# A change to a kernel

A Trainium2 kernel in raw Bass. Each change is traced through the code before it is run; then its result is given, and at the end why.

## The inputs

From the reference program:

~~~python
D_MODEL = 1024
BATCH = 1
SEQ = 512
DEPTH = 1
CHUNK = 64
Q_BLOCK = 128
EPS = 1e-6
DN_HEADS = 8
DN_DK = 128
DN_DV = 128
DN_CONV = 4
MLA_HEADS = 8
MLA_NOPE = 128
MLA_ROPE = 64
MLA_DV = 128
MLA_KV_RANK = 256
ROPE_THETA = 10000.0
D_FF = 2816
FFN_CONV = 3
DN_QK = DN_HEADS * DN_DK
DN_V = DN_HEADS * DN_DV
MLA_QD = MLA_HEADS * (MLA_NOPE + MLA_ROPE)
MLA_VD = MLA_HEADS * MLA_DV
IN_SPLITS = (DN_QK, DN_QK, DN_V, DN_V, DN_HEADS, DN_HEADS, MLA_QD, MLA_KV_RANK, MLA_ROPE, D_MODEL, D_MODEL)
D_IN = DN_QK * 2 + DN_V * 2 + DN_HEADS * 2 + MLA_QD + MLA_KV_RANK + MLA_ROPE + 2 * D_MODEL
HEAD_DIM = 64
RWKV_HEADS = 8
RWKV_WIDTH = RWKV_HEADS * HEAD_DIM
ATT_HEADS = 8
ATT_WIDTH = ATT_HEADS * HEAD_DIM
IDX_HEADS = 8
IDX_DIM = 64
DECAY_RANK = 64
AAA_RANK = 64
GATE_RANK = 128
MAX_TOPK = 256
D_FF_2 = ((8 * D_MODEL // 3 + 255) // 256) * 256
NORM_EPS = 1e-6
LNX_EPS = 64e-5
RWKV_COLS = 3 * RWKV_WIDTH + DECAY_RANK + AAA_RANK + GATE_RANK
ATT_COLS = 3 * ATT_WIDTH
def setup_inputs(seed=0):
    out = dict(first_inputs(seed))
    for name, value in second_inputs(seed + 1).items():
        if name != "x":
            out[name + "_2"] = value
    return out
def setup_inputs(seed=0):
    import zlib
    import numpy as np
    out = dict(_drawn_inputs(seed))
    spreads = {}
    factors = {'norm1_w': 7.674,
     'dn_norm_w': 8.0,
     'mla_kv_norm_w': 8.0,
     'mla_w_uk': 2.77,
     'mla_q_norm_w': 8.0,
     'mla_k_norm_w': 8.0,
     'norm2_w': 18.355,
     'ffn_conv_b': 25.565,
     'w_decay_up_2': 70.848,
     'k_k_2': 200.0,
     'k_a_2': 12.707,
     'lnx_g_2': 200.0,
     'lnx_b_2': 200.0,
     'norm1_g_2': 5.786,
     'w0_2': 26.568,
     'r_k_2': 6.86,
     'w_o_att_2': 23.841,
     'norm2_g_2': 64.0}
    for name, (base, spread) in spreads.items():
        noise = np.random.default_rng([zlib.crc32(name.encode()), seed]).standard_normal(out[name].shape)
        drawn = base * np.exp(spread * noise) if base else spread * noise
        out[name] = __import__('jax').numpy.asarray(drawn.astype(out[name].dtype))
    for name, factor in factors.items():
        out[name] = (out[name] * factor).astype(out[name].dtype)
    return out
~~~

## The kernel

This version passes the check below. Parts that the changes do not touch are left out, as marked.

~~~python
from contextlib import ExitStack
from itertools import chain
import numpy as np
import concourse.bass as bass
from concourse import mybir
F32 = mybir.dt.float32
F32R = mybir.dt.float32r
I32 = mybir.dt.int32
ALU = mybir.AluOpType
ACT = mybir.ActivationFunctionType
AX_X = mybir.AxisListType.X
P = 128
S = 512
D = 1024
KD = D // P
# ... lines 16 to 27 left out
LOW = -3e38
PANEL = 2048
SLOTS = 3
# ... lines 31 to 34 left out
class Jobs:
    def __init__(self):
        self.bank_of, self.use_of, self.last = {}, {}, {}
        self.turns, self.uses = {}, [0] * 8
        self.steps, self.open = 0, []
        self.panels, self.release, self.part = {}, [], []
    def begin(self, key, banks):
        n = self.turns.get(banks, 0)
        self.turns[banks] = n + 1
        b = banks[n % len(banks)]
        self.bank_of[key], self.use_of[key] = b, self.uses[b]
        self.uses[b] += 1
        self.open.append(key)
    def end(self, key, part):
        if key is None:
            key = self.open.pop()
        elif key in self.open:
            self.open.remove(key)
        self.steps += 1
        self.last[key] = self.steps
        if part is not None:
            self.last[key + (part,)] = self.steps
    def panel(self, stage, i):
        if (stage, i) not in self.panels:
            self.panels[stage, i] = len(self.panels)
            self.release.append(0)
            self.part.append(0)
        return self.panels[stage, i]
class Counting:
    def wait_ge(self, *wanted):
        pass
# ... lines 66 to 115 left out
ALL_BANKS, CHAIN_BANKS, DENSE_BANKS = tuple(range(8)), tuple(range(6)), (6, 7)
# ... lines 117 to 133 left out
def build(nc, a):
    jobs = Jobs()
    last, panels, panel_release, panel_part = jobs.last, jobs.panels, jobs.release, jobs.part
# ... lines 137 to 140 left out
    with ExitStack() as ctx:
# ... lines 142 to 144 left out
        def sem(name):
            if name not in sems:
                sems[name] = ctx.enter_context(nc.semaphore(name))
            return sems[name]
        with nc.sbuf_tensor("xT", [P, KD, S], F32) as xT:
# ... lines 150 to 153 left out
        with nc.sbuf_tensor("raw", [P, SLOTS, PANEL], F32) as raw:
            pass
        WL = sb("WL", [P, SLOTS, PANEL], F32R)
        with nc.sbuf_tensor("ar", [P, 50, S], F32) as ar:
# ... lines 158 to 163 left out
        modT = sb("modT", [P, 48])
        amp = sb("amp", [P, 2, KD])
# ... lines 166 to 169 left out
        st = sb("st", [P, 64])
# ... lines 171 to 176 left out
        pe_done = sem("pe_done")
        bank_read = [sem(f"bank{b}_read") for b in range(8)]
        panel_in = [sem(f"panel_in{s}") for s in range(SLOTS)]
# ... lines 180 to 183 left out
        def pst(name, i=0):
            return ps[:, bank(name, i), :]
# ... lines 186 to 196 left out
        def filled(eng, name, i=0):
            ahead(eng, name, i)
            eng.wait_ge(pe_done, last[name, i])
        def read(name, i=0):
            return bank_read[bank(name, i)], use(name, i) + 1
        def emptied(eng, name, i=0):
            ahead(eng, name, i)
            eng.wait_ge(*read(name, i))
        def linker(eng, chain):
            n = [0]
            def link(ins, s=None, value=None):
                if s is None:
                    n[0] += 1
                    s, value = chain, n[0]
                ins.then_inc(s, 1)
                eng.wait_ge(s, value)
            return link
        def tile(i):
            if i == EXTRA:
                return extra[:]
            if i >= 50:
                return (wide[:, 0, :], trig[:, 0, :], trig[:, 1, :], wide[:, 3, :])[i - 50]
            return ar[:, i, :]
        def tileR(i):
            return arR[:, i, :]
        def parts_in(high, low):
            return lambda k: (tileR(high[k]), tileR(low[k]))
        def h_mix(k):
            return hH[:, k, :], xL[:, k, :]
        def h_ff(k):
            return hH[:, k, :], tileR(H_LOW + k)
# ... lines 228 to 264 left out
        def spare(i):
            part = ar[:, 48 + i, :] if i < 2 else wide[:, i - 2, :] if i < 6 else trig[:, i - 6, :]
            return part.rearrange("p (h c) -> p h c", c=P)
# ... lines 268 to 283 left out
        def tok(which, t, lo=0, n=8):
            return sm4[:, which, t, lo:lo + n]
        SQUARES, RW_SQUARES = (19, 48), (24, 24)
        RS_K, QR_SQUARE, KSQ = (15, 48, 51, 52), (10, 15, 48, EXTRA), (14, 49, 10, EXTRA)
        KRW_SWAP, QR_SWAP, INDEX_SWAP, AQ_SWAP, AK_SWAP = 14, 44, 7, 12, 35
        Q_LOG, Q_SCALE = 0, 1
        SPLIT_AT = {"ckv": 0, "o_dn": 2, "o_mla": 10, "mix": 18, "y_rw": 26, "o_dsa": 30, "merged": 34}
        def part_ready(which, name, k):
            return sem(f"operand_{which}"), SPLIT_AT[name] + k + 1
# ... lines 293 to 298 stand in the diff
            def begin(name, i=0, banks=ALL_BANKS):
                if counting:
                    jobs.begin((name, i), banks)
                if use(name, i):
                    pe.wait_ge(bank_read[bank(name, i)], use(name, i))
            def end(ins, job=None, part=None):
                if counting:
                    jobs.end(job, part)
                ins.then_inc(pe_done, 1)
            def done_with(stage, i):
                if counting:
                    n = panels[stage, i]
                    panel_release[n] = jobs.steps
                    panel_part[n] = panel_part[n] or jobs.steps
            def panel(stage, i=0, width=256):
                n = jobs.panel(stage, i)
                pe.wait_ge(panel_low, n + 1)
                return [x[:, n % SLOTS, :].rearrange("p (k c) -> p k c", c=width) for x in (WH, WL)]
            def product(out, lhs, rhs, first, final):
                mm(out, lhs[0], rhs[0], start=first, stop=False)
                mm(out, lhs[0], rhs[1], start=False, stop=False)
                return mm(out, lhs[1], rhs[0], start=False, stop=final)
            def project(stage, src, jobs, ready=None, kt=KD, per=2, i0=0, banks=ALL_BANKS):
                for i in range(i0, i0 + jobs):
                    w = panel(stage, i // per, PANEL // kt)
                    begin(stage, i, banks)
                    for k in range(kt):
                        if ready and i == 0:
                            pe.wait_ge(*ready(k))
                        ins = product(pst(stage, i), [x[:, k, (i % per) * P:(i % per + 1) * P] for x in w], src(k), k == 0, k == kt - 1)
                    end(ins)
                    done_with(stage, i // per)
# ... lines 331 to 333 left out
            def project_by_k(jobs, src, ready, kt=KD, per=2):
                ws = [panel(stage, i // per, PANEL // kt) for stage, i in jobs]
                for stage, i in jobs:
                    begin(stage, i)
                def weights(j, k):
                    c = slice((jobs[j][1] % per) * P, (jobs[j][1] % per + 1) * P)
                    return [x[:, k, c] for x in ws[j]]
                last_of = [None] * len(jobs)
                for k in range(kt + 1):
                    if k < kt:
                        pe.wait_ge(*ready("high", k))
                        for j, (stage, i) in enumerate(jobs):
                            high_products(pst(stage, i), weights(j, k), src(k), k == 0)
                    if k:
                        pe.wait_ge(*ready("low", k - 1))
                        for j, (stage, i) in enumerate(jobs):
                            last_of[j] = mm(pst(stage, i), weights(j, k - 1)[0], src(k - 1)[1], start=False, stop=(k == kt))
                for (stage, i), ins in zip(jobs, last_of):
                    end(ins, (stage, i))
                    done_with(stage, i // per)
            def woven(stage, src, count, i0=0):
                for i in range(i0, i0 + count):
                    w = panel(stage, i // 2)
                    begin(stage, i, DENSE_BANKS)
                    for k in range(KD):
                        ins = product(pst(stage, i), [x[:, k, (i % 2) * P:(i % 2 + 1) * P] for x in w], src(k), k == 0, k == KD - 1)
                        if k == KD - 1:
                            end(ins)
                            done_with(stage, i // 2)
# ... lines 363 to 369 left out
            def tokens(x, t):
                return [part[:, t * P:(t + 1) * P] for part in x]
            def column_sums(name, i, squares, waits=(), sel="ones", banks=ALL_BANKS):
                begin(name, i, banks)
                for k, sq in enumerate(squares):
                    if k < len(waits):
                        pe.wait_ge(*waits[k])
                    ins = mm(pst(name, i), sel[k] if isinstance(sel, list) else const(sel), sq,
                             start=(k == 0), stop=(k == len(squares) - 1))
                end(ins)
# ... lines 380 to 382 left out
            def attention(name, units, score, value, smt, ptt, dense):
                n = len(units)
                for u in range(n + 2):
# ... lines 386 to 399 left out
                            begin((name, "turn", i), banks=CHAIN_BANKS)
                            for kt in range(qt + 1):
                                c = slice(kt * P, (kt + 1) * P)
                                ins = turn(pst((name, "turn", i))[:, c], tile(smt[i % 4])[:, c], const("ident"))
                            end(ins)
                    if u >= 2:
                        p, qt = units[u - 2]
                        for j in range(2):
                            emptied(pe, (name, "turn", 2 * (u - 2) + j))
# ... lines 409 to 419 stand in the diff
                        w = panel("down" + sfx, 3 * p + s)
                        nk = min(8, NF - 8 * s)
                        if p == 0:
                            pe.wait_ge(sem("gated_low" + sfx), min(8 * s + 8, NF))
                        for m, i in enumerate(jobs):
                            if s == 0:
                                begin("down" + sfx, i)
                            for k in range(nk):
                                kk = 8 * s + k
                                g = (tileR(G_HIGH + kk), tileR(G_LOW + kk)) if kk < NG else (hH[:, kk - NG, :], tileR(G_REST + kk - NG))
                                ins = product(pst("down" + sfx, i), [x[:, k, m * P:(m + 1) * P] for x in w], g, kk == 0, kk == NF - 1)
                            end(ins, ("down" + sfx, i), s)
                            done_with("down" + sfx, 3 * p + s)
            def block_1():
                def ada_rows(i):
                    pe.wait_ge(ada_in[i], 16)
                    begin("ada_rows", i)
                    for k in range(KD):
                        q = slice(32 * (k % 4), 32 * (k % 4) + 32)
                        ins = mm(pst("ada_rows", i)[q, :], st[:, k:k + 1].to_broadcast([P, 32]), tile(ADA_BASE[i] + k), start=(k < 4), stop=(k >= 4))
                    end(ins)
                def ada_columns(i):
                    emptied(pe, "ada_rows", i)
                    begin("ada", i)
                    for m in range(4):
                        ins = mm(pst("ada", i)[:, m:m + 1], tile(29 + i)[:, m * P:(m + 1) * P], st[:, 61:62], start=True, stop=True)
# ... lines 446 to 452 left out
                def first_projections(j, lo, hi):
                    i = QKV_ORDER[j]
                    w = panel("qkv", i // 2)
# ... lines 456 to 458 left out
                    for k in range(lo, hi + 1):
                        if k < hi:
                            if j == 0:
                                pe.wait_ge(*norm_step("high", "rms1", k))
                            high_products(out, [x[:, k, c] for x in w], h_mix(k), k == 0)
                        if k > lo:
                            if j == 0:
                                pe.wait_ge(*norm_step("low", "rms1", k - 1))
                            ins = mm(out, w[0][:, k - 1, c], h_mix(k - 1)[1], start=False, stop=(k == KD))
                    if hi == KD:
                        end(ins, ("qkv", i))
                        done_with("qkv", i // 2)
# ... lines 471 to 473 left out
                column_sums("rms1", 0, [tile(i) for i in (0, 6, 7)],
                            [norm_step("added", "rms1"), norm_step("squares", "rms1", 6), norm_step("squares", "rms1", 7)],
# ... lines 476 to 491 left out
                def unit_sums(g):
                    for n in range(4 * g, 4 * g + 4):
                        column_sums("l2", n, [tile(24 + n % 4)], [(sem("l2_sq"), n + 1)], banks=ALL_BANKS if g < 2 else SUM_BANKS)
# ... lines 495 to 650 left out
                for h in range(H):
                    column_sums("onorm", h, [tile(24 + h % 4)], [(sem("onorm_sq"), h + 1)], banks=(6, 7, 0, 2, 1, 4, 5))
# ... lines 653 to 664 left out
                column_sums("kvn", 0, [tile(12), tile(13)], [(sem("kv_sq"), i + 1) for i in range(2)])
# ... lines 666 to 681 left out
                w = panel("ukv", 0, D)
                latent = parts_in(CKV_HIGH, [CKV, CKV + 1])
                pe.wait_ge(*part_ready("low", "ckv", 1))
                for h in range(H):
                    begin("uk", h)
                    for k in range(2):
                        ins = product(pst("uk", h), [x[:, k, h * P:(h + 1) * P] for x in w], latent(k), k == 0, k == 1)
                    end(ins)
                done_with("ukv", 0)
                narrow_turn("qss", ("qss", 0), tile(MV + 7), H)
                w = panel("ukv", 1, D)
                for i in range(8):
                    t, half = i // 2, i % 2
                    begin("mv", i)
                    for k in range(2):
                        ins = product(pst("mv", i), tokens(latent(k), t), [x[:, k, half * S:(half + 1) * S] for x in w], k == 0, k == 1)
                    end(ins)
                    if i == 7:
                        done_with("ukv", 1)
                    if i % 4 == 3:
                        for h in range(i - 3, i + 1):
                            column_sums("kss", h, [tile(KSQ[h % 4])], [(sem("k_sq"), h + 1)])
# ... lines 704 to 726 left out
                          chain(woven("gate_dn0", h_mix, 2, 2), woven("gate_mla0", h_mix, 4), woven("gate_dn1", h_mix, 2)))
                for fb in range(2):
                    if fb:
                        project("gate_dn1", h_mix, 2, i0=2)
                    project(f"y_dn{fb}", parts_in(O_DN_HIGH, range(V0, V0 + 8)), 4, lambda k: part_ready("low", "o_dn", k))
                    if fb:
                        project("gate_mla1", h_mix, 4)
                    project(f"y_mla{fb}", parts_in(O_MLA_HIGH, range(QN, QN + 8)), 4, lambda k: part_ready("low", "o_mla", k))
# ... lines 735 to 742 stand in the diff
            def block_2():
                pe.wait_ge(consts_in, 16)
                column_sums("rms3", 0, [tile(i) for i in (42, 48, 49)],
                            [norm_step("added", "rms3"), norm_step("squares", "rms3", 6), norm_step("squares", "rms3", 7)])
                project_by_k([("wag", 0), ("rkv", 4)], h_mix, lambda part, k: norm_step(part, "rms3", k))
                project("rkv", h_mix, 1, i0=5)
                pe.wait_ge(small2_in, 16)
                pe.wait_ge(sem("lora_act"), 1)
# ... lines 751 to 759 left out
                for p in range(4):
                    column_sums("kkn", p, [tile(KK_T[p])], [(sem("kk_sq"), p + 1)], sel="same64")
# ... lines 762 to 790 left out
                def bonus(p):
                    column_sums("bon", p, [tile(KK_T[p])], [(sem("bonus_in"), p + 1)], sel="same64", banks=CHAIN_BANKS)
# ... lines 793 to 960 left out
                for p in range(4):
                    column_sums("gvar", p, [tile(36 + p)], [(sem("gn_sq"), p + 1)], sel="same64")
# ... lines 963 to 1015 left out
        def _(sp):
# ... lines 1017 to 1020 left out
            def load_panel(stage, i, n):
                if n >= SLOTS:
                    sp.wait_ge(pe_done, panel_release[n - SLOTS])
                dst, src = raw[:, n % SLOTS, :], a["panels"][PANEL_AT[stage] + i]
                if (stage, i) in NARROW_PART:
                    name, w = NARROW_PART[stage, i]
                    dst, src = (x.rearrange("p (k c) -> p k c", k=KD) for x in (dst, src))
                    sp.dma_start(dst[:, :, 0:w], a[name]).then_inc(panel_in[n % SLOTS], 16)
                    dst, src = dst[:, :, w:], src[:, :, w:]
                sp.dma_start(dst, src).then_inc(panel_in[n % SLOTS], 16)
# ... lines 1031 to 1034 left out
            sp.dma_start(xT[:], a["xT"]).then_inc(x_in, 16)
# ... lines 1036 to 1043 left out
            for (stage, i), n in panels.items():
# ... lines 1045 to 1084 left out
                if (stage, i) == ("wo", 0):
                    sp.wait_ge(pe_done, last["gate_mla1", 3])
                    sp.dma_start(xT[:], a["xT"]).then_inc(x_in, 16)
                if (stage, i) == ("rkv", 2):
                    for i in range(0, KD, 2):
                        emptied(sp, "down", i)
                        emptied(sp, "down", i + 1)
                        sp.dma_start(a["out"][:, i:i + 2, :], xT[:, i:i + 2, :]).then_inc(sem(f"x_kept{i // 2}"), 16)
                    sp.wait_ge(pe_done, last["rms3", 0])
# ... lines 1094 to 1097 left out
                if (stage, i) == ("wout", 0):
                    for j in range(KD // 2):
                        sp.wait_ge(sem(f"x_kept{j}"), 16)
                    sp.wait_ge(pe_done, last["gate_b", 7])
                    sp.dma_start(xT[:], a["out"]).then_inc(sem("x3_in"), 16)
            for i in range(0, KD, 2):
                sp.wait_ge(sem("y_out"), i + 2)
                sp.dma_start(a["out"][:, i:i + 2, :], xT[:, i:i + 2, :]).then_inc(out_sent, 16)
# ... lines 1106 to 1110 left out
        def _(act):
# ... lines 1112 to 1114 left out
            def split(value):
                while highs[0] < len(panel_release):
# ... lines 1117 to 1120 left out
                    act.wait_ge(panel_in[n % SLOTS], 16 * panel_loads(n))
                    link(nc.scalar.copy(WH[:, n % SLOTS, :], raw[:, n % SLOTS, :]), panel_high, n + 1)
            def high(dst, src, done, value):
                link(nc.scalar.copy(dst, src), done, value)
            def high_input(name, shift=None, part=(0, KD), stage=None):
                for i in range(*part):
                    if stage and i == 2:
                        ahead(act, *stage)
                    act.wait_ge(*norm_step("scaled", name, i))
                    if shift is None:
                        high(hH[:, i, :], tile(T_OF[name] + i % 4), *norm_step("high", name, i))
                    else:
                        link(af(hH[:, i, :], tile(T_OF[name] + i % 4), ACT.Identity, bias=shift(i)), *norm_step("high", name, i))
            def high_gated(sfx, i):
                if i < NG:
                    emptied(act, "up" + sfx, 4 * (i // 2) + 2 + i % 2)
                    high(tileR(G_HIGH + i), tile(i % 4), sem("gated_high" + sfx), i + 1)
            def high_rest(sfx):
                for i in range(NG, NF):
# ... lines 1140 to 1142 left out
                    high(hH[:, i - NG, :], tile(G_REST + i - NG), sem("gated_high" + sfx), i + 1)
            def squares(name, base, k=KD):
                for i in range(k):
                    link(af(tile(base + i), xT[:, i, :], ACT.Square), *norm_step("squares", name, i))
            def norm_squares(job, name, base):
                for i in range(KD):
                    if i < KD - 1:
                        emptied(act, job, i)
                    else:
                        logarithm_next()
                        act.wait_ge(*read(job, i))
                    link(af(tile(base + i), xT[:, i, :], ACT.Square), *norm_step("squares", name, i))
            def rstd(job, i, tmp, out, scale, done, value, bias="eps", power_bias=0.0):
                if job[:3] == "rms":
                    act.wait_ge(pe_done, last[job, i])
# ... lines 1158 to 1161 left out
            def logarithm_next():
                nc.scalar.preload_act_table_set("natural_log_exp_and_others")
# ... lines 1164 to 1173 left out
            def attention(name, units, scale, smt, ptt, out, before, between):
                n = len(units)
                for u in range(n + 2):
                    before(u)
                    if u < n:
# ... lines 1179 to 1182 left out
                        for j in range(2):
                            i = 2 * (u % 2) + j
                            ins = af(tile(smt[i])[:, 0:w], tile(smt[i])[:, 0:w], ACT.Exp, bias=st[:, i:i + 1],
                                     scale=scale(p, qt, j), accum_out=st[:, 4 + i:5 + i])
# ... lines 1187 to 1202 left out
            def gelu(sfx):
                for p in range(11):
                    for i in (2 * p, 2 * p + 1):
                        emptied(act, "up" + sfx, 4 * p + i % 2)
                        link(af(tile(i % 4), tile(i % 4), ACT.Gelu), sem("gelu" + sfx), i + 1)
# ... lines 1208 to 1224 left out
            def block_1():
                act.wait_ge(cols_in, 32)
                link(af(st[:, 0:8], cT[:], ACT.Silu), sem("silu_c"), 1)
# ... lines 1228 to 1341 left out
                logarithm_next()
# ... lines 1343 to 1351 left out
                for i in range(2):
                    link(af(tile(12 + i), tile(CKV + i), ACT.Square), sem("kv_sq"), i + 1)
                for i in range(12):
# ... lines 1355 to 1361 left out
                    else:
                        link(af(tile(QR_SQUARE[i - H]), pst("mq", i), ACT.Square), sem("qr_sq"), i - H + 1)
# ... lines 1364 to 1368 left out
                    if i == 3:
                        logarithm_next()
                        rstd("kvn", 0, tile(14), tile(15), 1.0 / RANK, sem("kv_rstd"), 1)
                        for k in range(2):
                            act.wait_ge(sem("ckv"), k + 1)
                            high(tileR(CKV_HIGH[k]), tile(CKV + k), *part_ready("high", "ckv", k))
                act.wait_ge(sem("kr_w"), 1)
                link(af(krope[:], krope[:], ACT.Square), sem("kr_sq"), 1)
# ... lines 1377 to 1381 left out
                logarithm_next()
                filled(act, "qss_turn")
                turned = pst("qss_turn")[:, 0:NT * H].rearrange("p (t h) -> p t h", h=H)
                link(af(sm4[:, Q_LOG, :, 0:H], turned, ACT.Ln, bias=col("eps"), scale=1.0 / 192), *read("qss_turn"))
                link(af(sm4[:, Q_SCALE, :, 0:H], sm4[:, Q_LOG, :, 0:H], ACT.Exp, bias=st[:, 58:59], scale=-0.5), sem("q_scale"), 1)
# ... lines 1387 to 1396 left out
                def mla_between(u):
                    if u in (5, 9, 13, 17):
                        for h in (u // 2 - 2, u // 2 - 1):
                            high(tileR(O_DN_HIGH[h]), tile(V0 + h), *part_ready("high", "o_dn", h))
# ... lines 1401 to 1408 left out
                for j, (name, m) in enumerate(WOVEN_GATES):
                    if j == 2:
                        for h in range(H):
                            high(tileR(O_MLA_HIGH[h]), tile(QN + h), *part_ready("high", "o_mla", h))
                    link(af(tile(GATE[name][m]), tile(GATE[name][m]), ACT.Sigmoid), sem("gate_ready"), j + 1)
                for n, (name, m) in enumerate([("gate_dn1", 2), ("gate_dn1", 3)] + [("gate_mla1", m) for m in range(4)]):
                    filled(act, name, m)
                    act.wait_ge(sem("gate_used"), n + 1)
                    link(af(tile(GATE[name][m]), pst(name, m), ACT.Sigmoid), *read(name, m))
                for i in range(KD):
                    if i >= 4:
                        ahead(act, "y_mla1", i - 4)
                    act.wait_ge(sem("mix"), i + 1)
# ... lines 1422 to 1428 stand in the diff
            def block_2():
                norm_squares("down", "rms3", 42)
                ahead(act, "down", KD - 1)
                rstd("rms3", 0, tile(38), tile(39), 1.0 / D, *norm_step("rstd", "rms3"))
                high_input("rms3")
                def key_parts(p):
                    emptied(act, "rkv", 4 + p)
                    link(af(tile(KK_T[p]), tile(KT + p), ACT.Square, scale=col("k_k", p)), sem("kk_sq"), p + 1)
                    link(nc.scalar.mul(tile(KAP + p), tile(KT + p), col("k_k", p)), sem("kap_scaled"), p + 1)
                def decays(p):
                    act.wait_ge(sem("g_cum"), p + 1)
                    gc = tile(40 + p)
                    link(af(tile(LD + p), tile(LD + p), ACT.Exp, scale=-RATE))
                    link(af(tile(EGC_T[p]), gc, ACT.Exp, scale=-RATE))
                    link(af(sm2[:, EC + 8 * p:EC + 8 * p + 8], gc[:, 63:S:64], ACT.Exp, scale=-RATE))
                    link(af(gc, gc, ACT.Exp, scale=RATE), sem("decays"), p + 1)
# ... lines 1445 to 1459 left out
                logarithm_next()
# ... lines 1461 to 1466 left out
                for p in range(4):
                    act.wait_ge(pe_done, last["kkn", p])
                    link(af(pst("kkn", p), pst("kkn", p), ACT.Ln, bias=st[:, 60:61], scale=float(2 ** 20)))
                    link(af(pst("kkn", p), pst("kkn", p), ACT.Exp, scale=-0.5, bias=col("ln1024")), sem("kk_rstd"), p + 1)
# ... lines 1471 to 1541 left out
                for p in range(4):
                    emptied(act, "gmean", p)
                    link(af(tile(36 + p), tile(RHO + p), ACT.Square), sem("gn_sq"), p + 1)
                logarithm_next()
                rstds("gvar", range(4), (40, 41, 42, 43), 1.0 / 64, sem("gn_rstd"), bias="lnx")
                for p in range(4):
# ... lines 1548 to 1550 left out
                    high(tileR(Y_HIGH[p]), tile(RHO + p), *part_ready("high", "y_rw", p))
# ... lines 1552 to 1578 left out
                def dsa_between(u):
                    if u in (5, 9, 13, 17):
                        p = u // 4 - 1
                        high(tileR(OA_HIGH[p]), tile(OA + p), *part_ready("high", "o_dsa", p))
# ... lines 1583 to 1591 left out
                for m in range(8):
                    ahead(act, "ya", m)
                    act.wait_ge(sem("merged"), m + 1)
                    high(tileR(MERGE_HIGH[m]), tile(MERGE + m), *part_ready("high", "merged", m))
                for i in range(KD):
                    if i < KD - 1:
                        emptied(act, "wout", i)
                    else:
                        logarithm_next()
                        act.wait_ge(*read("wout", i))
                    link(af(hH[:, i, :], xT[:, i, :], ACT.Identity, scale=col("norm2_2", i)), *norm_step("high", "rms4", i))
                    link(af(tile(i), xT[:, i, :], ACT.Square), *norm_step("squares", "rms4", i))
                ahead(act, "wout", 7)
                rstd("rms4", 0, tile(8), tile(RMS4_RSTD), 1.0 / D, *norm_step("rstd", "rms4"))
# ... lines 1606 to 1617 left out
                norm_squares("down_2", "rms5", 42)
                rstd("rms5", 0, tile(8), tile(9), 1.0 / D, *norm_step("rstd", "rms5"))
# ... lines 1620 to 1622 left out
        def _(dve):
            link = linker(dve, sem("dve_chain"))
            v = nc.vector
            tt, ts, stt = v.tensor_tensor, v.tensor_scalar, v.scalar_tensor_tensor
            def low(dst, src, high_part):
                return tt(dst, src, high_part.bitcast(F32), ALU.subtract)
            def low_part(name, k, t, base):
                dve.wait_ge(*part_ready("high", name, k))
                link(low(tileR(base + k), tile(base + k), tileR(t)), *part_ready("low", name, k))
            def lows(name, high_tiles, base):
                for k, t in enumerate(high_tiles):
                    low_part(name, k, t, base)
            def normed(name, rs, scale, shift, dst, kept=None, part=(0, KD)):
                dve.wait_ge(*norm_step("rstd", name))
                for i in range(part[0], part[1] + 2):
                    if i < part[1]:
                        link(stt(tile(T_OF[name] + i % 4), xT[:, i, :], scale(i), rs, ALU.mult, ALU.mult), *norm_step("scaled", name, i))
# ... lines 1640 to 1645 stand in the diff
                        if shift is None:
                            link(low(dst(j), t, h), *norm_step("low", name, j))
                        else:
                            link(stt(dst(j), t, shift(j), h.bitcast(F32), ALU.add, ALU.subtract), *norm_step("low", name, j))
            def causal_conv(job, i, out, taps, done, value, bias=None, tapped=None):
                src = pst(job, i)
                n = len(taps)
                if tapped:
                    dve.wait_ge(*tapped)
                else:
                    link(ts(out, src, taps[-1], bias, ALU.mult, ALU.add if bias is not None else ALU.bypass))
                for j in range(1, n):
                    ins = stt(out[:, j:S], src[:, 0:S - j], taps[n - 1 - j], out[:, j:S], ALU.mult, ALU.add)
# ... lines 1659 to 1662 left out
            def unit_inverses(low, temporary, squares, blocks_job, gathered):
                lower, unit = ar[:, low:low + 2, :], ps[:, DENSE_BANKS[0]:DENSE_BANKS[1] + 1, :]
                low3, unit3 = rows32(lower), rows32(unit)
                dve.wait_ge(sem(gathered), NT)
                for b in range(2):
                    link(v.transpose(low3[:, 16 * b:16 * b + 16, :], squares_by_column(squares[0], b)))
                for b in range(2):
                    filled(dve, blocks_job, b)
                    link(ts(unit[:, b, :], lower[:, b, :], -1.0, None, ALU.mult))
                link(v.memset(unit.rearrange("p a c -> p (a c)")[:, 0:1024:33], 1.0))
                yield
                for k in range(1, 31):
                    n = 31 - k
                    product = tile(temporary)[:, 0:n * k].rearrange("p (i j) -> p i j", j=k)
                    link(tt(product, low3[:, k + 1:32, k:k + 1].to_broadcast([P, n, k]), unit3[:, k:k + 1, 0:k].to_broadcast([P, n, k]), ALU.mult))
                    link(tt(unit3[:, k + 1:32, 0:k], unit3[:, k + 1:32, 0:k], product, ALU.subtract))
                    yield
                for b in range(2):
                    link(v.transpose(squares_by_column(squares[1], b), unit3[:, 16 * b:16 * b + 16, :]), *read(blocks_job, b))
# ... lines 1682 to 1685 left out
            def attention(name, units, negated, smt, bias, between):
                n = len(units)
                for u in range(n + 1):
                    if u >= 1:
# ... lines 1690 to 1693 left out
                        link(v.reciprocal(st[:, 12 + i:14 + i], st[:, 4 + i:6 + i]))
                        for j in range(2):
                            r, x = st[:, 12 + i + j:13 + i + j], tile(smt[i + j])[:, 0:w]
                            if j == 0:
                                link(ts(x, x, r, None, ALU.mult))
                            else:
                                link(ts(x, x, r, None, ALU.mult), sem(f"{name}_probs"), u)
                    if u < n:
                        p, qt = units[u]
                        w = (qt + 1) * P
                        for j in range(2):
# ... lines 1705 to 1708 left out
                            link(v.tensor_tensor_reduce(out=tile(smt[i])[:, 0:w], in0=pst((name, "scores", 2 * u + j))[:, 0:w], in1=bias(qt),
                                                        scale=1.0, scalar=LOW, op0=ALU.add, op1=ALU.max,
                                                        accum_out=st[:, 8 + i:9 + i]), *read((name, "scores", 2 * u + j)))
                        i = 2 * (u % 2)
                        link(negated(st[:, i:i + 2], st[:, 8 + i:10 + i], p, qt), sem(f"{name}_peak"), u + 1)
                    between(u)
            def gated_up(sfx, conv):
                for p in range(11):
                    for j in range(2):
                        i, job = 2 * p + j, 4 * p + j
                        filled(dve, "up" + sfx, job)
                        if i >= 4:
                            dve.wait_ge(sem("gated_low" + sfx), min(i - 3, NG))
                        conv(job, i, tile(i % 4))
                    for j in range(2):
                        i, job = 2 * p + j, 4 * p + 2 + j
                        filled(dve, "up" + sfx, job)
                        dve.wait_ge(sem("gelu" + sfx), i + 1)
                        link(tt(tile(i % 4) if i < NG else tile(G_REST + i - NG), tile(i % 4), pst("up" + sfx, job), ALU.mult), *read("up" + sfx, job))
            def tell(s, value):
                link(v.memset(st[:, 63:64], 0.0), s, value)
            def rope(x, swapped, s, value):
                link(tt(tile(swapped), tile(swapped), trig[:, 1, :], ALU.mult))
                link(tt(tile(x), tile(x), trig[:, 0, :], ALU.mult))
                link(tt(tile(x), tile(x), tile(swapped), ALU.add), s, value)
            def block_1():
# ... lines 1735 to 1755 left out
                link(v.memset(st[96:97, 61:62], 1.0), sem("one_in_32"), 1)
                for half in range(2):
# ... lines 1758 to 1761 left out
                    normed("rms1", tile(24), lambda i: amp[:, 0, i:i + 1], lambda i: modT[:, i:i + 1], lambda i: xL[:, i, :],
                           part=(k.start, k.stop))
# ... lines 1764 to 1785 left out
                link(stt(sm4[:, G, :, 0:8], sm4[:, AB_X, :, 0:8], -1.0, bm(sm4[:, AB_R, 0, 8:16], NT), ALU.mult, ALU.mult), sem("g_ready"), 1)
# ... lines 1787 to 1790 left out
                link(tt(sm4[:, KDEC, :, 0:8], sm4[:, GC, :, 8:16], sm4[:, GCB, :, 0:8], ALU.subtract), sem("gc_dve"), 1)
# ... lines 1792 to 1883 left out
                for h in range(H):
                    dve.wait_ge(sem("o_rstd"), h + 1)
                    link(stt(tile(V0 + h), tile(V0 + h), col("dn_norm"), tile(28 + h % 4), ALU.mult, ALU.mult), sem("o_scaled"), h + 1)
# ... lines 1887 to 1902 left out
                for k in range(2):
                    link(stt(tile(CKV + k), tile(CKV + k), col("kv_norm", k), tile(15), ALU.mult, ALU.mult), sem("ckv"), k + 1)
                lows("ckv", CKV_HIGH, CKV)
                link(ts(tile(KRW), krope[:], col("kn_rope"), None, ALU.mult), sem("kr_w"), 1)
# ... lines 1907 to 1912 left out
                link(ts(tile(40), tile(40), col("inv_freq"), None, ALU.mult))
                for i in range(2):
                    dst = tile(41) if i == 0 else tile(42)
                    link(ts(tile(43), tile(40), 1.0 / (2 * np.pi), 0.25 * i, ALU.mult, ALU.add))
                    link(ts(tile(43), tile(43), 12582912.0, None, ALU.add))
                    link(ts(tile(43), tile(43), -12582912.0, None, ALU.add))
                    link(stt(dst, tile(43), -TURN[0], tile(40), ALU.mult, ALU.add))
                    link(stt(dst, tile(43), -TURN[1], dst, ALU.mult, ALU.add))
                    link(stt(dst, tile(43), -TURN[2], dst, ALU.mult, ALU.add))
                    if i:
                        link(ts(dst, dst, float(np.float32(np.pi / 2)), None, ALU.add))
                    link(ts(dst, dst, PI_IN, -PI_IN, ALU.min, ALU.max), sem("angle"), i + 1)
                ada_out(11)
                link(stt(amp[:, 1, :], modT[:, 32:40], 1.0, col("norm2", 0, 8), ALU.add, ALU.mult))
# ... lines 1927 to 1932 left out
                weights = st[:, 59:60]
                link(tt(weights, col("qn_nope"), col("kn_nope"), ALU.mult))
                dve.wait_ge(sem("kr_sq"), 1)
                for h in range(H):
                    dve.wait_ge(sem("nope_sq"), H + h + 1)
                    sq = tile(KSQ[h % 4])[0:64, :]
                    link(tt(sq, sq, krope[0:64, :], ALU.add), sem("k_sq"), h + 1)
                for h in range(H):
# ... lines 1941 to 1943 left out
                    link(stt(tile(KN + h), tile(KN + h), weights, rs, ALU.mult, ALU.mult))
# ... lines 1945 to 1949 left out
                def negated_by_query(out, top, p, qt):
                    return stt(out, top, -1.0, sm4[:, Q_SCALE, qt, 2 * p:2 * p + 2], ALU.mult, ALU.mult)
# ... lines 1952 to 1962 left out
                for fb in range(2):
# ... lines 1964 to 1968 left out
                    for m in range(4):
                        g = gate(f"gate_mla{fb}", m)
                        filled(dve, f"y_mla{fb}", m)
                        link(tt(g, g, pst(f"y_mla{fb}", m), ALU.mult), *read(f"y_mla{fb}", m))
                        link(tt(tile(MIX + 4 * fb + m), tile(MIX + 4 * fb + m), g, ALU.add), sem("mix"), 4 * fb + m + 1)
                        tell(sem("gate_used"), 8 * fb + 4 + m + 1)
                        if fb:
                            for k in (2 * m, 2 * m + 1):
                                low_part("mix", k, MIX_HIGH[k], MIX)
                dve.wait_ge(x_in, 32)
# ... lines 1979 to 1989 stand in the diff
                    link(stt(xT[:, i, :], pst("down", i), modT[:, 40 + i:41 + i], xT[:, i, :], ALU.mult, ALU.add), *read("down", i))
            def block_2():
                link(ts(sm2[:, OM_MU:OM_MU + 14], col("mu", 0, 14), -1.0, 1.0, ALU.mult, ALU.add))
                link(ts(sm2[:, OM_KA:OM_KA + 4], col("k_a", 0, 4), -1.0, 1.0, ALU.mult, ALU.add))
                normed("rms3", tile(39), lambda i: col("norm1_2", i), None, lambda i: xL[:, i, :], "x_kept")
                def mix(j):
                    i = RKV_ORDER[j]
                    job, n = ("rkv", i) if i < 12 else ("wag", 0) if i == 12 else ("gd", 1)
                    filled(dve, job, n)
                    causal_conv(job, n, tile(i), [col("mu", i), sm2[:, OM_MU + i:OM_MU + i + 1]], None, None)
                def factor(p):
                    emptied(dve, "aup", 3)
                    link(ts(tile(FACTOR[p]), tile(BT + p), col("k_a", p), sm2[:, OM_KA + p:OM_KA + p + 1], ALU.mult, ALU.add), sem("key_factor"), p + 1)
# ... lines 2003 to 2007 left out
                for p in range(4):
                    emptied(dve, "wup", p)
                    link(v.tensor_tensor_scan(tile(40 + p), wide[:, 3, :], tile(LD + p), 0.0, ALU.mult, ALU.add))
                    link(tt(tile(LD + p), tile(40 + p), tile(LD + p), ALU.subtract), sem("g_cum"), p + 1)
# ... lines 2012 to 2018 left out
                for p in range(4):
                    ahead(dve, "kkn", p)
                    dve.wait_ge(sem("kk_rstd"), p + 1)
                    link(stt(pst("kkn", p), pst("kkn", p), 1e12, tile(KAP + p), ALU.min, ALU.mult))
# ... lines 2023 to 2065 left out
                def inverted(t):
                    for hf in range(2):
                        filled(dve, ("rw_xt5", t, hf))
                        link(tt(pair(RW_AX + 2 * t, hf), heads4(("rw_xt5", t, hf)), pair(RW_AX + 2 * t, hf), ALU.subtract), *read(("rw_xt5", t, hf)))
# ... lines 2070 to 2125 left out
                for n, i in enumerate((4, 0, 1, 2, 3)):
# ... lines 2127 to 2131 left out
                    link(tt(tile(QI + i), tile(INDEX_SWAP + i), tile(INDEX_COS + i), ALU.add), sem("index_roped"), n + 1)
                for i in range(24):
# ... lines 2134 to 2137 left out
                    if h == 0:
                        link(ts(acc, tile(REL[i % 2])[:, 0:w], wt, None, ALU.mult), sem("index_used"), i + 1)
                    else:
                        link(stt(acc, tile(REL[i % 2])[:, 0:w], wt, acc, ALU.mult, ALU.add), sem("index_used"), i + 1)
# ... lines 2142 to 2167 left out
                def merged_low(k):
                    dve.wait_ge(*part_ready("high", "merged", k))
                    link(low(tileR(MERGE_LOW[k]), tile(MERGE + k), tileR(MERGE_HIGH[k])), *part_ready("low", "merged", k))
                for m in range(8):
# ... lines 2172 to 2174 left out
                    link(tt(tile(MERGE + m), tile(MERGE + m), tile(GB[m]), ALU.add), sem("merged"), m + 1)
# ... lines 2176 to 2179 left out
                def weighted_low(i):
                    dve.wait_ge(*norm_step("high", "rms4", i))
# ... lines 2182 to 2189 left out
                dve.wait_ge(*norm_step("rstd", "rms4"))
# ... lines 2191 to 2203 left out
                dve.wait_ge(*norm_step("rstd", "rms5"))
                for i in range(KD):
                    link(stt(xT[:, i, :], xT[:, i, :], col("normf", i), tile(9), ALU.mult, ALU.mult), sem("y_out"), i + 1)
# ... lines 2207 to 2209 left out
        def _(pool):
# ... lines 2211 to 2229 left out
            def add_squares(name, base, stage=None):
                for i in range(1, KD - 2):
                    if stage:
                        ahead(pool, stage, i)
                    pool.wait_ge(*norm_step("squares", name, i))
# ... lines 2235 to 2239 left out
            def low_gated(sfx):
                for i in range(NF):
                    ahead(pool, "up" + sfx, 43 if i >= NG else 4 * (i // 2) + 2 + i % 2)
                    pool.wait_ge(sem("gated_high" + sfx), i + 1)
                    if i < NG:
                        link(tt(tileR(G_LOW + i), tile(i % 4), tileR(G_HIGH + i).bitcast(F32), ALU.subtract), sem("gated_low" + sfx), i + 1)
                    else:
                        rest = G_REST + i - NG
                        link(tt(tileR(rest), tile(rest), hH[:, i - NG, :].bitcast(F32), ALU.subtract), sem("gated_low" + sfx), i + 1)
            def block_1():
# ... lines 2250 to 2252 left out
                pool.wait_ge(*norm_step("low", "rms1", HALF - 1))
                for n in range(16):
# ... lines 2255 to 2259 left out
                    if n >= 4:
                        pool.wait_ge(pe_done, last["l2", n - 4])
# ... lines 2262 to 2313 left out
                for i in range(2 * H):
# ... lines 2315 to 2325 left out
                    if i == H + 2:
                        pool.wait_ge(pe_done, last["qss", 0])
                    if i >= H + 4:
                        pool.wait_ge(pe_done, last["kss", i - H - 4])
# ... lines 2330 to 2376 left out
def _panels(w, width=256, size=PANEL):
# ... lines 2378 to 2380 left out
    for n in range(0, w.shape[1], width):
        for k in range(0, kt, per):
            part = w[k * P:min(kt, k + per) * P, n:n + width]
# ... lines 2384 to 2410 left out
def lay_out(i):
# ... lines 2412 to 2416 left out
    panels = []
# ... lines 2418 to 2459 left out
~~~

## The check

Each version is built for the chip and then run in the instruction-level simulator with its race detector on. The run must end, and the outputs must be finite and agree with the reference within bounds. A version can fail by a data race, a semaphore race, a deadlock, NaN or inf, wrong values, a read of memory that it has not written, or a refusal by the build. The simulator fills memory that was never written with NaN and refuses most reads of bytes that still belong to an earlier tile.

## Change 1, to the kernel above

~~~diff
--- before.py
+++ after.py
@@ -293,6 +293,9 @@
         def norm_step(what, name, i=0):
             n = int(name[3:]) - 1
             return sem(f"norm_{what}"), n + 1 if what in ("rstd", "added") else KD * n + i + 1
+        UP_HIGH, UP_LOW = 32, 42
+        def up_weighted(part, k):
+            return sem(f"up_weighted_{part}"), k + 1
         T_OF = {"rms1": 25, "rms2": 10, "rms3": 34, "rms4": 10}
         def tensor_program(pe, te, counting):
             mm, turn = te.matmul, te.transpose
@@ -409,11 +412,30 @@
                         begin((name, "values", u - 2), banks=CHAIN_BANKS)
                         end(value(pst((name, "values", u - 2)), p, qt, [tile(i) for i in ptt]))
             def feed_forward(sfx, norm):
-                project_by_k([("up" + sfx, 0), ("up" + sfx, 1)], h_ff, lambda part, k: norm_step(part, norm, k))
                 if sfx:
+                    project_by_k([("up" + sfx, 0), ("up" + sfx, 1)], h_ff, lambda part, k: norm_step(part, norm, k))
                     column_sums("rms4", 0, [tile(i) for i in (0, 6, 7)],
                                 [norm_step("added", "rms4"), norm_step("squares", "rms4", 6), norm_step("squares", "rms4", 7)])
-                project("up" + sfx, h_ff, 42, i0=2)
+                    project("up" + sfx, h_ff, 42, i0=2)
+                else:
+                    w = panel("up")
+                    begin("up")
+                    for k in range(KD):
+                        if k == 2:
+                            column_sums("rms2", 0, [tile(i) for i in (24, 30, 31)],
+                                        [norm_step("added", "rms2"), norm_step("squares", "rms2", 6), norm_step("squares", "rms2", 7)])
+                        pe.wait_ge(*up_weighted("low", k))
+                        ins = product(pst("up"), [x[:, k, 0:P] for x in w], (tileR(UP_HIGH + k), tileR(UP_LOW + k)), k == 0, k == KD - 1)
+                    end(ins)
+                    done_with("up", 0)
+                    begin("up_shift", 0, (3,))
+                    for j, part in enumerate(w):
+                        for k in range(KD):
+                            ins = mm(pst("up_shift")[:, 0:1], part[:, k, 0:P].bitcast(F32), modT[:, 24 + k:25 + k],
+                                     start=(j + k == 0), stop=(j * k == KD - 1))
+                    end(ins)
+                    project_by_k([("up", 1), ("up", 2)], h_ff, lambda part, k: norm_step(part, norm, k))
+                    project("up", h_ff, 41, i0=3)
                 for p in range(4):
                     jobs = (2 * p, 2 * p + 1)
                     for s in range(3):
@@ -735,8 +757,6 @@
                 mixed = parts_in(MIX_HIGH, range(MIX, MIX + 8))
                 project_by_k([("wo", 0), ("wo", 1)], mixed, lambda part, k: part_ready(part, "mix", k))
                 project("wo", mixed, 6, i0=2)
-                column_sums("rms2", 0, [tile(i) for i in (24, 30, 31)],
-                            [norm_step("added", "rms2"), norm_step("squares", "rms2", 6), norm_step("squares", "rms2", 7)])
                 feed_forward("", "rms2")
             def head64(x, h):
                 return x[64 * (h % 2):64 * (h % 2) + 64]
@@ -1422,7 +1442,14 @@
                     if i == 0:
                         filled(act, "y_dn1", 3)
                     high(tileR(MIX_HIGH[i]), tile(MIX + i), *part_ready("high", "mix", i))
-                norm_squares("wo", "rms2", 24)
+                for i in range(KD):
+                    if i < KD - 1:
+                        emptied(act, "wo", i)
+                    else:
+                        logarithm_next()
+                        act.wait_ge(*read("wo", i))
+                    link(af(tile(24 + i), xT[:, i, :], ACT.Square), *norm_step("squares", "rms2", i))
+                    link(af(tileR(UP_HIGH + i), xT[:, i, :], ACT.Identity, scale=amp[:, 1, i:i + 1]), *up_weighted("high", i))
                 rstd("rms2", 0, tile(8), tile(9), 1.0 / D, *norm_step("rstd", "rms2"))
                 high_input("rms2", lambda i: modT[:, 24 + i:25 + i], stage=("rms2", 0))
                 gelu("")
@@ -1640,6 +1667,8 @@
                     if i >= part[0] + 2:
                         j = i - 2
                         dve.wait_ge(*norm_step("high", name, j))
+                        if name == "rms2" and j == 0:
+                            dve.wait_ge(pe_done, last["up", 0])
                         if kept and j % 2 == 0:
                             dve.wait_ge(sem(f"{kept}{j // 2}"), 16)
                         t, h = tile(T_OF[name] + j % 4), hH[:, j, :]
@@ -1979,11 +2008,17 @@
                 for i in range(KD):
                     filled(dve, "wo", i)
                     link(stt(xT[:, i, :], pst("wo", i), modT[:, 16 + i:17 + i], xT[:, i, :], ALU.mult, ALU.add), *read("wo", i))
+                    dve.wait_ge(*up_weighted("high", i))
+                    link(stt(tileR(UP_LOW + i), xT[:, i, :], amp[:, 1, i:i + 1], tileR(UP_HIGH + i).bitcast(F32), ALU.mult, ALU.subtract),
+                         *up_weighted("low", i))
                 normed("rms2", tile(9), lambda i: amp[:, 1, i:i + 1], lambda i: modT[:, 24 + i:25 + i],
                        lambda i: tileR(H_LOW + i))
                 def conv(job, i, dst):
                     causal_conv("up", job, dst, [col("fconv", 3 * i + j) for j in range(3)], None, None, bias=col("fbias", i))
-                filled(dve, "rms2")
+                filled(dve, "up_shift")
+                link(v.tensor_copy(st[:, 62:63], pst("up_shift")[:, 0:1]), *read("up_shift"))
+                link(tt(pst("up"), pst("up"), tile(9), ALU.mult))
+                link(ts(pst("up"), pst("up"), st[:, 62:63], None, ALU.add))
                 gated_up("", conv)
                 for i in range(KD):
                     filled(dve, "down", i)
~~~

### Trace

1. The diff, hunk by hunk.
 - New names `UP_HIGH, UP_LOW = 32, 42` (tiles 32–39 and 42–49) and semaphores `up_weighted_high`, `up_weighted_low`.
 - PE `feed_forward`: with an empty `sfx`, job up 0 takes the weighted, unnormalised x. The `rms2` sums sit at k == 2 inside it, `up_shift` goes to bank 3, jobs 1 and 2 go through `project_by_k`, and 41 more start at 3.
 - PE `block_1`: the old `rms2` sums go.
 - ACT: `norm_squares("wo", ...)` is written out, with an added Identity into tiles 32–39.
 - DVE `normed`: a wait on up 0 before the first low of rms2.
 - DVE `block_1`: the low part into tiles 42–49; then `st[:, 62:63]`, and a scale and add in the bank of up 0.

2. Algebra. The old operand is x·amp·rstd + shift. Since rstd depends on the token only, Wᵀ of it is rstd·Wᵀ(x·amp) + Wᵀshift. The new code multiplies the bank by `tile(9)` (rstd, one value per column) and adds `st[:, 62:63]` (one value per output row). `causal_conv` reads the bank afterwards, so its taps see the same numbers. The shift sums both weight parts: j = 0 takes WH, j = 1 takes WL. This closes.

3. Flags of `up_shift`. `start=(j + k == 0)` holds only at j = 0, k = 0. `stop=(j * k == KD - 1)` gives 0 for j = 0, and 7 only at j = 1, k = 7, the last trip. The output is column 0 only, and DVE reads only `[:, 0:1]`, so no unwritten PSUM is read. The lhs is the bitcast F32 weight and the rhs an F32 `modT` column: both fp32, as in the one-column product of `ada_columns`.

4. Nested jobs. `begin("up")` opens up 0, `column_sums` opens rms2, and its `end(ins)` pops the newest, rms2. The later `end(ins)` pops up 0. With s the step of rms2, up 0 is s+1 and up_shift s+2. The PE completes matmuls in program order, as the Trainium skill's TensorE page states, so the `pe_done` counts mean those jobs.

5. Does the rms2 group disturb the open up 0 group? Both take successive turns of `ALL_BANKS`, so their banks are b and b+1 mod 8. The Trainium skill's PSUM page says a first matmul clears the written-bits of its own 2 KiB bank only. Up 0 keeps its partial sums of k = 0, 1.

6. Bank 3. `begin("up_shift", 0, (3,))` waits for every earlier use of bank 3 to be read. A wo job there is read by DVE, and rms2 by ACT's rstd; both proceed. If up 0 itself had bank 3 there would be a cycle: up 0 is emptied in `gated_up`, after DVE's `filled(dve, "up_shift")`. The start turn of `ALL_BANKS` rests on jobs left out, so b cannot be counted here. No printed line puts up 0 in bank 3. A later up job in bank 3 waits for the copy's `*read("up_shift")`, and DVE reaches that copy with no up job after up_shift needed: `normed` needs ACT's rstd and high parts and `last["up", 0]`.

7. Panels. `done_with("up", 0)` is called before up_shift reads the same panel: is it freed too early? Job 1 uses panel 1 // 2 = 0 again, and `project_by_k` calls `done_with("up", 0)` after it, overwriting `panel_release[n] = jobs.steps`. SP waits for that last value, so up_shift is covered. Jobs 1 and 2 need panels 0 and 1 together: two of three slots. Jobs 1, 2 and 3..43 with job 0 make 44.

8. Can ACT wait for rms2 before it has split panel up 0? The PE now needs `panel_low` for that panel before rms2, while `rstd("rms2", ...)` waits on `pe_done` without a printed `ahead`. Panels per stage: wo 0–3, then up 0. With three slots, up 0 takes the slot of wo 1, released after wo job 3, and up 1 that of wo 2, released after job 5. ACT calls `emptied(act, "wo", i)`, hence `ahead`, for i up to 6. The test inside `split` is left out. If it goes by released slots, both panels are split before rstd. If it goes by the step of the panel's first use, up 0 would come too late and the PE and ACT would wait on each other. The printed `ahead(act, "down", KD - 1)` before the rms3 rstd may tell something: down jobs 6 and 7 share their panels, so of these two readings an `ahead` on job 7 adds something only under the released-slot one. That favours progress without proving it.

9. The two-way wait between ACT and DVE at trip i = 0: DVE updates xT[0], which increments the bank's read semaphore; ACT wakes, writes the square and tile 32, and raises high to 1; DVE then writes tile 42 and raises low to 1. Trip 4 is the same with tiles 36 and 46. Trip 7: ACT waits on `*read("wo", 7)` and raises high to 8. ACT never waits on low, so no cycle. `up_weighted_high` and `up_weighted_low` each have one incrementer, linked, so values are met in order. The PE waits on low k+1, which implies high k+1.

10. At k == 2 the PE waits for squares 6 and 7 and the pool's sum. These need ACT and DVE trips to 7, which need the wo jobs, all issued earlier on the PE. Low 0 and 1 precede. No cycle.

11. Tiles 32–39 and 42–49 while wo still runs. ACT writes tile 32 after wo 0 is emptied, with wo 2..7 still reading MIX and `MIX_HIGH`. Those constants are left out, so overlap cannot be excluded or shown. Tiles 24–31 already carried the squares at that time. All PE work before wo 0 has completed by then. Later reuse: `H_LOW` is written after `dve.wait_ge(pe_done, last["up", 0])`, which comes before low j = 0 and thus all eight. The pool's `G_LOW` writes follow ACT's `G_HIGH` writes and so `emptied(act, "up", ...)`, later still.

12. Operands. ACT's Identity with an `amp` column scale into an F32R tile has the form of the rms4 line. The DVE `stt` reads two SBUF tensors, both from partition 0. The scale reads one PSUM tensor and one SBUF tensor, within the one-PSUM-input limit in the Trainium skill, and writes fp32 to PSUM. Each is linked, so the next DVE instruction sees it. `tile(9)` was awaited through the rstd step.

13. The removed `filled(dve, "rms2")`: its wait value s is below s+2 of `filled(dve, "up_shift")`, which also covers up 0. `st[:, 62:63]` is written by the copy before its read; printed code uses 58–61 and 63, and no printed line holds a value in 62. `modT[:, 24 + k]` is already used by ACT's shift, and the PE reaches it after low 7.

14. Weighing. No certain fault is found. The riskiest new access is the weight read by up_shift after the first `done_with`; `panel_release[n] = jobs.steps` at job 1 closes it. Left-out facts stay open: the split test, the bank of up 0, the MIX tiles. If one fails, a hang over panel up 0 or bank 3 comes first, then a race on tiles 32–49. The forecast is that it passes.

Verdict before the run: it passes the check (chance of passing: 72 in 100).

### Result

The version passed the check. It also gave the right result on a Trainium2 chip.

## Why change 1 passed

A near version read memory that it had not written, or went out of bounds:

~~~text
RuntimeError: Attempt to read data for sbuf tensor raw (id: 10) accessed memory that's potentially conflicting with
  - WL (line 143, 
~~~

From that version to this one:

~~~diff
--- before.py
+++ after.py
@@ -429,8 +429,9 @@
                     end(ins)
                     done_with("up", 0)
-                    begin("up_shift")
-                    whole = raw[:, panels["up", 0] % SLOTS, :].rearrange("p (k c) -> p k c", c=256)
-                    for k in range(KD):
-                        ins = mm(pst("up_shift")[:, 0:1], whole[:, k, 0:P], modT[:, 24 + k:25 + k], start=(k == 0), stop=(k == KD - 1))
+                    begin("up_shift", 0, (3,))
+                    for j, part in enumerate(w):
+                        for k in range(KD):
+                            ins = mm(pst("up_shift")[:, 0:1], part[:, k, 0:P].bitcast(F32), modT[:, 24 + k:25 + k],
+                                     start=(j + k == 0), stop=(j * k == KD - 1))
                     end(ins)
                     project_by_k([("up", 1), ("up", 2)], h_ff, lambda part, k: norm_step(part, norm, k))
~~~

The near version broke at the weight operand of `up_shift`. In this kernel `raw` is declared inside a `with` whose body is `pass`, and `WL` of the same `[P, SLOTS, PANEL]` shape follows at once. The message pairs exactly those two tensors, so `WL` takes over the bytes of `raw`. A panel lands in `raw` and ACT copies it to `WH`. The low part is then held in `WL`; the lines that write it are left out.

`panel` waits on `panel_low`, so when the PE holds `w` the slot already belongs to `WL`. The near version still read `whole = raw[:, panels["up", 0] % SLOTS, :]`, and the simulator refused it: "Attempt to read data for sbuf tensor raw ... potentially conflicting with - WL". The deciding rule is in the check and the message: the simulator refuses most reads of bytes under one tensor's name while they belong to another. ACT may read `raw` only while the slot holds the freshly loaded panel.

The passing lines loop `for j, part in enumerate(w)` and add the `WH` and `WL` products, which together make the weight again, through the names that own the bytes. The slot stays held because `project_by_k` calls `done_with("up", 0)` after job 1 and overwrites `panel_release[n]`.

The near diff also moves `up_shift` from `ALL_BANKS` to `(3,)`. The message does not concern that, and no run of the `raw` read with bank 3 is shown.

The trace in hindsight. The forecast was right. Step 2 carried it, with "j = 0 takes WH, j = 1 takes WL", and step 7 kept the panel held until job 1. The trace never asked whether `raw` still held the panel, so the near fault went unnamed.

Steps 6, 8 and 11 left doubts resting on unprinted lines: the bank of up 0, the test in `split` and the MIX tiles. The run ended without deadlock or race, which settles them for this build: up 0 does not hold bank 3, and the split of panel up 0 does not wait on rms2 in a cycle. Step 8 leaned on a guess drawn from `ahead(act, "down", KD - 1)`.

To carry over. When a change adds a second use of a weight panel that is split in place into high and low parts, check which tensor name owns the slot's bytes at that moment, and that the slot's release counts the new reader.
